# A change to a kernel

A Trainium2 kernel in raw Bass. Each change is traced through the code before it is run; then its result is given, and at the end why.

## The inputs

From the reference program:

~~~python
D_MODEL = 1024
BATCH = 1
SEQ = 256
DEPTH = 1
DEC_BATCH = 8
DEC_SEQ = 8
PAST_LEN = 2048
PAGE_SIZE = 128
HEAD_DIM = 64
N_Q_HEADS = 8
N_KV_HEADS = 2
GROUP = N_Q_HEADS // N_KV_HEADS
ATTN_WIDTH = N_Q_HEADS * HEAD_DIM
KV_WIDTH = N_KV_HEADS * HEAD_DIM
WINDOW = 128
ROPE_THETA = 500000.0
ROPE_DIM = HEAD_DIM // 4
CONV_WIDTH = D_MODEL - ATTN_WIDTH
CONV_K = 31
MIX_WIDTH = ATTN_WIDTH + CONV_WIDTH
IN_WIDTH = ATTN_WIDTH + 2 * KV_WIDTH + 2 * CONV_WIDTH
N_EXPERTS = 32
TOP_K = 4
D_FF = D_MODEL
SWIGLU_LIMIT = 7.0
SWIGLU_ALPHA = 1.702
MOE_BLOCK = 256
RMS_EPS = 1e-5
LN_EPS = 1e-5
kernel_name = "hymba_swa_sink_conformer_conv_moe_step"
_drawn_inputs = setup_inputs
def setup_inputs(seed: int = 0) -> dict:
    key = jax.random.key(seed)
    ks = jax.random.split(key, 24)
    f32 = jnp.float32
    nrm = lambda k, shape, s: jax.random.normal(k, shape, f32) * s
    return {
        "x_prompt": nrm(ks[0], (BATCH, SEQ, D_MODEL), 1.0),
        "x_sample": nrm(ks[1], (DEC_BATCH, DEC_SEQ, D_MODEL), 1.0),
        "cache_k": nrm(ks[2], (DEPTH, DEC_BATCH, WINDOW, N_KV_HEADS, HEAD_DIM), 1.0),
        "cache_v": nrm(ks[3], (DEPTH, DEC_BATCH, WINDOW, N_KV_HEADS, HEAD_DIM), 1.0),
        "state_conv": nrm(ks[4], (DEPTH, DEC_BATCH, CONV_K - 1, CONV_WIDTH), 0.5),
        "attn_norm_g": 1.0 + nrm(ks[5], (DEPTH, D_MODEL), 0.01),
        "w_in": nrm(ks[6], (DEPTH, D_MODEL, IN_WIDTH), D_MODEL ** -0.5),
        "attn_sinks": nrm(ks[7], (DEPTH, N_Q_HEADS), 0.5),
        "conv_w": nrm(ks[8], (DEPTH, CONV_K, CONV_WIDTH), CONV_K ** -0.5),
        "conv_b": nrm(ks[9], (DEPTH, CONV_WIDTH), 0.01),
        "conv_ln_g": 1.0 + nrm(ks[10], (DEPTH, CONV_WIDTH), 0.01),
        "conv_ln_b": nrm(ks[11], (DEPTH, CONV_WIDTH), 0.01),
        "w_out": nrm(ks[12], (DEPTH, MIX_WIDTH, D_MODEL), MIX_WIDTH ** -0.5),
        "ffn_norm_g": 1.0 + nrm(ks[13], (DEPTH, D_MODEL), 0.01),
        "router_w": nrm(ks[14], (DEPTH, D_MODEL, N_EXPERTS), D_MODEL ** -0.5),
        "router_b": nrm(ks[15], (DEPTH, N_EXPERTS), 0.01),
        "w1": nrm(ks[16], (DEPTH, N_EXPERTS, D_MODEL, 2 * D_FF), D_MODEL ** -0.5),
        "b1": nrm(ks[17], (DEPTH, N_EXPERTS, 2 * D_FF), 0.01),
        "w2": nrm(ks[18], (DEPTH, N_EXPERTS, D_FF, D_MODEL), D_FF ** -0.5),
        "b2": nrm(ks[19], (DEPTH, N_EXPERTS, D_MODEL), 0.01),
        "final_norm_g": 1.0 + nrm(ks[20], (D_MODEL,), 0.01),
    }
def setup_inputs(seed=0):
    import zlib
    import numpy as np
    out = dict(_drawn_inputs(seed))
    spreads = {}
    factors = {'attn_sinks': 8.0, 'b1': 8.0, 'b2': 8.0, 'final_norm_g': 5.882}
    for name, (base, spread) in spreads.items():
        noise = np.random.default_rng([zlib.crc32(name.encode()), seed]).standard_normal(out[name].shape)
        drawn = base * np.exp(spread * noise) if base else spread * noise
        out[name] = __import__('jax').numpy.asarray(drawn.astype(out[name].dtype))
    for name, factor in factors.items():
        out[name] = (out[name] * factor).astype(out[name].dtype)
    return out
~~~

## The kernel

This version passes the check below. Parts that the changes do not touch are left out, as marked.

~~~python
from contextlib import ExitStack
import concourse.bass as bass
from concourse import mybir
F32 = mybir.dt.float32
U32 = mybir.dt.uint32
I32 = mybir.dt.int32
ALU = mybir.AluOpType
ACT = mybir.ActivationFunctionType
AX = mybir.AxisListType
P = 128
D = 1024
KD = D // P
NT = 3
TOK = 320
TPAD = NT * P
PROMPT = 256
NB = 8
NS = 8
W = 128
HD = 64
G = 4
CW = 512
CJ = CW // P
TAPS = 31
CTX = TAPS - 1
E = 32
F = 1024
FT = F // P
SLOTS = 64
TOPK = 4
XB = 4
MAXB = 54
MAGIC = 1.5 * 2.0 ** 23
HALF = 0.5 - 1.0 / 128
ORDER = (2, 0, 1)
EPS = 1e-5
LIMIT = 7.0
ALPHA = 1.702
C_ID, C_UP, C_ONE, C_ROT, C_IS = 0, 128, 256, 384, 512
C_IM = 640
C_IE = C_IM + MAXB
C_TK = C_IE + E
C_PAD = C_TK + NT
C_S1 = C_PAD + NT + 1
C_SG = C_S1 + 1
C_E32 = C_SG + G
C_N = C_E32 + E + 1
C_SEL = C_N
C_PAIR = C_SEL + 3 * P
C_ALL = C_PAIR + P
A_COS, A_SIN = 0, TOK
A_CK = 2 * TOK
A_SK = A_CK + NT * 8
A_MP = A_SK + NT * 8
A_MS = A_MP + 2 * W
A_N = A_MS + 2 * 192
OUTS = 2 * (1 + NB) + 1 + NB
GROUPS = [(0, 4, 128, 0, 7), (1, 4, 128, 512, 1), (0, 4, 256, 1024, 3), (1, 4, 256, 2048, 5),
          (0, 2, 192, 3072, 0), (1, 2, 192, 3584, 2)]
GATE, LIN, MIX = 0, 1, 2
SWITCH = 24
def tables():
# ... lines 63 to 83 left out
    late = np.tile(np.arange(SLOTS) + 2 * P - TPAD, 2)[None, :]
# ... lines 85 to 88 left out
    pos = np.concatenate([np.arange(PROMPT), np.tile(2048 + np.arange(NS), NB)]).astype(np.float32)
# ... lines 90 to 92 left out
    scale = HD ** -0.5
# ... lines 94 to 112 left out
def hybrid_step(nc, x_prompt, x_sample, cache_k, cache_v, state_conv, attn_norm_g, w_in, attn_sinks,
# ... lines 114 to 116 left out
    with ExitStack() as ctx:
        def sb(name, shape, dt=F32):
            return ctx.enter_context(nc.sbuf_tensor(name, shape, dt))
        def sem(name):
            return ctx.enter_context(nc.semaphore(name))
        def bc(ap, n):
            return ap.unsqueeze(len(ap.shape)).to_broadcast([*ap.shape, n])
        WA = sb("WA", [P, 16384])
        WB = sb("WB", [P, 16384])
# ... lines 126 to 134 left out
        aS = W2[:, 1144:1144 + 4 * 304].rearrange("p (j b t) -> p j b t", j=CJ, b=NB)
        c2 = WA[:, 8192:12288]
        c3 = WA[:, 12288:16384]
        xn = c2[:, 0:3072].rearrange("p (i n) -> p i n", i=NT)
        qT = c2[:, 0:1024].rearrange("p (g t) -> p g t", g=G)
        qS = c2[:, 1024:1280].rearrange("p (b g t) -> p b g t", b=NB, g=G)
        yc = c2[:, 1280:2560].rearrange("p (j t) -> p j t", j=CJ)
        kcT = c2[:, 2560:3584].rearrange("p (b n) -> p b n", b=NB)
        kT = c2[:, 3584:3968]
        st_rows = c3[0:120, 2048:3072].rearrange("p (q n) -> p q n", q=2)
        cw_rows = c3[0:TAPS, 3072:3584]
        par_rows = c3[0:20, 3584:3712]
        gain_rows = c3[0:4, 3712:3968]
# ... lines 148 to 151 left out
        SALL = c3
        C = sb("C", [P, C_N])
        ident = C[:, C_ID:C_ID + P]
        ones = C[:, C_ONE:C_ONE + P]
        X = sb("X", [P, NT, D])
        XT = sb("XT", [P, KD, TPAD])
        mixT = XT
        M1 = sb("M1", [P, 2752])
        A = M1[:, 0:A_N]
        kv = M1[:, 1344:2112].rearrange("p (i n) -> p i n", i=NT)
        sg = M1[:, 2112:2752].rearrange("p (j t) -> p j t", j=2)
        H = [M1[:, 0:1024], M1[:, 1024:2048]]
# ... lines 164 to 166 left out
        par = sb("par", [P, 28])
# ... lines 168 to 172 left out
        small = sb("small", [P, 160])
        ssq, var, std, rstd = (small[:, 3 * n:3 * n + 3] for n in range(4))
        sinks8 = small[:, 136:144]
        idle, eps = small[:, 152:153], small[:, 153:154]
# ... lines 177 to 183 left out
        XTf = XT[:, :, :].rearrange("p k t -> p (k t)")
# ... lines 185 to 220 left out
        GT = M1[:, 2112:2112 + TPAD]
        PS = ctx.enter_context(nc.psum_tensor("PS", [P, 8, 512], F32))
        KVP = PS[:, 0:2, :].rearrange("p b n -> p (b n)")[:, 0:768].rearrange("p (i n) -> p i n", i=NT)
        consts_in, aconsts_in, rows_in, st_in = sem("consts_in"), sem("aconsts_in"), sem("rows_in"), sem("st_in")
        x_in = [sem(f"x_in{i}") for i in range(NT)]
        caches_in, late_in = sem("caches_in"), sem("late_in")
        ug_in = [sem(f"ug_in{c}") for c in range(4)]
# ... lines 228 to 230 left out
        tail_in = sem("tail_in")
        out_done, new_out, y_out = sem("out_done"), sem("new_out"), sem("y_out")
        h_out = [sem(f"h_out{i}") for i in range(NT)]
        names = ("pads rstd_ok xna_ok early_tp st_tp par_ok st_ok pad_ok ssq_ok ssqv_ok var_ok std_ok xn_ok xt_tp xt_v xt_a ug_done sg_ok a_ok "
                 "conv_ok kv_done kv_ok q_done rot_done rq_ok qT_ok krot_ok kT_tp kT_ok kc_tp kc_ok s_done s_evac nm_ok "
                 "exp_ok den_ok p_ok pa_ok pt_done pt_ok o_done o_ok ln1 xc_ok sq_ok ln2 lnv_ok lns_ok z_ok mixc_ok "
                 "ct_tp ct_ok op_done x2_ok ssq2_ok var2_ok std2_ok h_ok h_tp hT_ok hT_used lg_done lgs_ok d_ok ge_ok m_ok g_ok rk_done an_ok "
                 "res_done ohm_ok rhs_ok route_ok stab_ok tab_done tab_ok gt_tp gt_ok vec act pool").split()
        S = {n: sem(n) for n in names}
# ... lines 240 to 255 left out
        def load_w1(eng, u, e, chunks=range(4)):
            for c in chunks:
                src = w1_v[:, e, c, :] if isinstance(e, int) else \
                    w1_v[:, bass.ds(e, 1), c, :].rearrange("p o n -> p (o n)")
                eng.dma_start(w1buf[u][:, c], src).then_inc(w1_in[u][c], 16)
        def load_w2(eng, e, chunks=range(2)):
            for c in chunks:
                src = w2_v[:, e, c, :] if isinstance(e, int) else \
                    w2_v[:, bass.ds(e, 1), c, :].rearrange("p o n -> p (o n)")
                eng.dma_start(w2buf[:, 4 * c:4 * c + 4, :].rearrange("p k n -> p (k n)"), src).then_inc(w2_in[c], 16)
# ... lines 266 to 271 left out
        def rows_of(k):
            o = 256 * chunk_of(k) + k // 4
            return slice(o, o + 255, 2)
        def chunk_of(k):
            return 2 * (k % 2) + k // 2 % 2
        PT_ORDER = [(0, 0), (1, 0), (2, 0), (2, 1), (3, 0), (3, 1), (4, 0), (5, 0)]
        PT_BANK = [7, 1, 0, 2, 0, 2, 0, 2]
        PT_N = len(PT_ORDER)
        def pt_moves(n):
            g, kb = PT_ORDER[n]
            o, b = GROUPS[g][3], PT_BANK[n]
            if g < 4:
                return [(SALL[:, o + 512 * kb:o + 512 * kb + 512], PS[:, b, :])]
            return [(SALL[:, o:o + 256], PS[:, b, 0:256]), (SALL[0:64, o + 256:o + 512], PS[0:64, b, 256:512])]
        def turned_p(eng, copy, n):
            eng.wait_ge(S["pt_done"], n + 2 if n in (2, 4) else n + 1)
            for dst, src in pt_moves(n):
                last = copy(dst, src)
            return last
        OB = [(3, 4), (5, 6)]
        LATE = 7
        UG = [(0, 1), (2, 3), (4, 5), (7, 1)]
        block = ctx.enter_context(nc.Block())
        @block.sync
        def _(sp):
            for i in range(2):
                sp.dma_start(X[:, i, :], x_prompt[0, P * i:P * i + P, :]).then_inc(x_in[i], 16)
            sp.dma_start(X[0:64, 2, :], x_sample.rearrange("b t n -> (b t) n")).then_inc(x_in[2], 16)
            sp.dma_start(C[:, :], consts[:, 0:C_N]).then_inc(consts_in, 16)
            for t0, t1 in ((0, 16), (16, TAPS)):
                sp.dma_start(cw_rows[t0:t1, :], conv_w[0, t0:t1, :]).then_inc(st_in, 16)
            sp.dma_start(st_rows, state_conv[0].rearrange("b t n -> (b t) n").rearrange("(q p) n -> p q n", q=2)).then_inc(st_in, 16)
            for c in range(4):
                sp.dma_start(win[:, 2 * c:2 * c + 2, 768:1792], win_v[:, 2 * c:2 * c + 2, 768:1792]).then_inc(ug_in[c], 16)
            for c in range(2):
                sp.dma_start(win[:, 4 * c:4 * c + 4, 0:768], win_v[:, 4 * c:4 * c + 4, 0:768]).then_inc(qkv_in, 16)
            sp.dma_start(A, aconsts).then_inc(aconsts_in, 16)
            sp.dma_start(ck_rows, cache_k[0].rearrange("b w h d -> w b (h d)")).then_inc(caches_in, 16)
            sp.dma_start(cv_rows, cache_v[0].rearrange("b w h d -> w b (h d)")).then_inc(caches_in, 16)
# ... lines 311 to 325 left out
            sp.wait_ge(S["q_done"], 4)
            sp.wait_ge(S["ug_done"], CJ)
            load_w1(sp, 1, 1, range(3))
            sp.wait_ge(S["ct_ok"], 2)
# ... lines 330 to 349 left out
            for n in range(2):
                sp.dma_start(gfin2[64 * n:64 * n + 64, :], final_norm_g[512 * n:512 * n + 512].partition_broadcast(64))\
                    .then_inc(tail_in, 16)
            sp.dma_start(M1[:, 1536:2048], consts[:, C_SEL:C_ALL]).then_inc(tail_in, 16)
            sp.wait_ge(S["tab_ok"], 5)
            with sp.Fori(0, SWITCH // 2) as i:
# ... lines 356 to 383 left out
        def _(act):
            step = [0]
            def own(ins):
                step[0] += 1
                ins.then_inc(S["act"], 1)
                act.wait_ge(S["act"], step[0])
            for dst, src in rows:
                act.dma_start(dst, src).then_inc(rows_in, 16)
            act.wait_ge(S["pads"], 2)
            act.activation(idle, eps, ACT.Sqrt)
            for n, i in enumerate((0, 2)):
                act.wait_ge(x_in[i], 16)
                act.activation(XTf[:, 0:1024], X[:, i, :], ACT.Square, accum_out=ssq[:, i:i + 1]).then_inc(S["ssq_ok"], 1)
                act.wait_ge(S["ssq_ok"], n + 1)
            act.wait_ge(S["var_ok"], 1)
            act.activation(std, var, ACT.Sqrt).then_inc(S["std_ok"], 1)
            act.wait_ge(S["rstd_ok"], 1)
            act.activation(xn[:, 2, :], X[:, 2, :], ACT.Copy, scale=rstd[:, 2:3]).then_inc(S["xna_ok"], 1)
            act.wait_ge(S["early_tp"], 1)
            act.copy(par[:, :], PS[:, 7, 0:28]).then_inc(S["par_ok"], 1)
            act.wait_ge(S["par_ok"], 1)
            for k in range(1, KD, 2):
                act.wait_ge(S["xt_tp"], k + 1)
                act.activation(XT[:, k, :], PS[:, k, 0:TPAD], ACT.Copy, scale=par[:, k:k + 1]).then_inc(S["xt_a"], 1)
            act.wait_ge(S["st_tp"], 1)
            act.copy(cwT[:, :, :], PS[:, 4, 0:CJ * TAPS].rearrange("p (j t) -> p j t", j=CJ)).then_inc(S["par_ok"], 1)
            for j in range(CJ):
                act.copy(aS[:, j, :, 0:CTX],
                         PS[:, 2 + j // 2, 256 * (j % 2):256 * (j % 2) + 240].rearrange("p (b t) -> p b t", b=NB))\
                    .then_inc(S["st_ok"], 1)
            for j in range(CJ - 1):
                act.wait_ge(S["ug_done"], j + 1)
                if j >= 2:
                    act.wait_ge(S["a_ok"], j - 1)
                act.activation(sg[:, j % 2, :], PS[:, UG[j][1], 0:TOK], ACT.Sigmoid).then_inc(S["sg_ok"], 1)
            act.wait_ge(S["kv_done"], 1)
            act.copy(kv[:, :, :], KVP).then_inc(S["kv_ok"], 1)
            act.wait_ge(S["kc_tp"], 1)
            for n, bank in enumerate((1, 7)):
                last = act.copy(c2[:, 2560 + 512 * n:3072 + 512 * n], PS[:, bank, :])
            last.then_inc(S["kc_ok"], 1)
            act.wait_ge(S["kT_tp"], 1)
            act.copy(kT, PS[:, 0, 0:TPAD]).then_inc(S["kT_ok"], 1)
            for g in range(G):
                act.wait_ge(S["rot_done"], g + 1)
                act.copy(qT[:, g, :], PS[:, 3 + g, 0:PROMPT])
                act.copy(qS[:, :, g, :], PS[:, 3 + g, PROMPT:TOK].rearrange("p (b t) -> p b t", b=NB)).then_inc(S["qT_ok"], 1)
            def exps(g):
                h, R, K, o, _ = GROUPS[g]
                act.wait_ge(S["nm_ok"], g + 1)
                for r in range(R):
                    s = SALL[:, o + K * r:o + K * r + K]
                    act.activation(s, s, ACT.Exp, bias=nm[:, g, r:r + 1], accum_out=rs[:, g, r:r + 1])
                act.activation(sd[:, g, 0:R], sd[:, g, 0:R], ACT.Exp).then_inc(S["exp_ok"], 1)
            def norms(g):
                h, R, K, o, _ = GROUPS[g]
                act.wait_ge(S["den_ok"], g + 1)
                act.wait_ge(S["exp_ok"], g + 1)
                for r in range(R):
                    s = SALL[:, o + K * r:o + K * r + K]
                    last = act.activation(s, s, ACT.Copy, scale=den[:, g, r:r + 1])
                last.then_inc(S["pa_ok"], 1)
            def turned(n0, n1):
                for n in range(n0, n1):
                    turned_p(act, act.copy, n).then_inc(S["pt_ok"], 1)
            exps(0)
            exps(1)
# ... lines 451 to 455 left out
            exps(5)
            act.wait_ge(S["ug_done"], CJ)
            act.wait_ge(S["a_ok"], CJ - 2)
            act.activation(sg[:, 1, :], PS[:, UG[3][1], 0:TOK], ACT.Sigmoid).then_inc(S["sg_ok"], 1)
            turned(0, 2)
            norms(4)
            turned(2, 4)
            norms(5)
            act.wait_ge(S["o_done"], 2)
            act.copy(mixT[:, 0:G, 0:W], PS[:, LATE, :].rearrange("p (g t) -> p g t", g=G)).then_inc(S["o_ok"], 1)
            turned(4, 8)
            act.wait_ge(S["ct_tp"], 1)
# ... lines 468 to 504 left out
            with act.Fori(0, total) as m:
                act.wait_ge(g_ready, m + 1)
                act.activation(sig, gate, ACT.Sigmoid, scale=ALPHA).then_inc(sig_ready, 1)
                for c in range(2):
                    act.wait_ge(htp_ready, 2 * m + c + 1)
                    act.copy(hT[:, 2 * c:2 * c + 2], PS[:, c, 0:256].rearrange("p (s h t) -> p s h t", s=2, h=2))\
                        .then_inc(hT_ready, 1)
                act.wait_ge(w2_used[1], m + 1)
                act.copy(ysb, PS[:, MIX, :]).then_inc(y_ready, 1)
            act.activation(idle, ones[:, 0:1], ACT.Sqrt)
            act.wait_ge(acc_done, 1)
            act.activation(junk[:, 2, 0:512], PS[:, LATE, :], ACT.Square, accum_out=ssq[:, 2:3]).then_inc(fssq, 1)
            act.wait_ge(pair_done, 1)
            act.activation(std[:, 2:3], PS[:, GATE, 0:1], ACT.Sqrt, scale=1.0 / D, bias=eps).then_inc(fstd, 1)
            for i in range(2):
                act.wait_ge(acc_done, i + 2)
                act.activation(junk[:, i, :].rearrange("p (h n) -> p h n", h=2), PS[:, OB[i][0]:OB[i][0] + 2, :], ACT.Square,
                               accum_out=ssq[:, i:i + 1]).then_inc(fssq, 1)
                act.wait_ge(fssq, i + 2)
                act.activation(std[:, i:i + 1], ssq[:, i:i + 1], ACT.Sqrt, scale=1.0 / D, bias=eps).then_inc(fstd, 1)
        @block.tensor
        def _(pe):
            mm = nc.tensor.matmul
            tp = nc.tensor.transpose
            def keep_clock(n, bank):
                for _ in range(n):
                    mm(PS[:, bank, :], ident, b1q[:, :], start=True, stop=True)
            def turn_rows(n):
                if n:
                    pe.wait_ge(S["hT_ok"], 2 * n)
                for s in range(2):
                    pe.wait_ge(S["x2_ok"], 2 * n + s + 1)
                    for k in range(s, KD, 2):
                        last = tp(PS[:, s, P * (k // 2):P * (k // 2) + P], X[:, ORDER[n], rows_of(k)], ident)
                    last.then_inc(S["h_tp"], 1)
            def logits(n):
                o = E * ORDER[n]
                for s in range(2):
                    pe.wait_ge(S["hT_ok"], 2 * n + s + 1)
                    for k in range(s, KD, 2):
                        last = mm(PS[:, 2, o:o + E], hTr[:, k, :], rw[:, 2 * chunk_of(k) + k // 4, :], start=(k == 0), stop=(k == KD - 1))
                last.then_inc(S["lg_done"], 1)
            def turn_x():
                for k in range(4):
                    o = 256 * (k % 2) + k // 2
                    last = tp(PS[:, LIN, P * k:P * k + P], xg[:, o:o + 255:2], ident)
                last.then_inc(xtp_ready, 1)
            def combine(tiles):
                for i in tiles:
                    if i == 2:
                        last = mm(PS[:, LATE, :], back[:, 2 * P:3 * P], ysb, start=False, stop=True, skip_group_check=True)
                    else:
                        for n in range(2):
                            hp = slice(64 * n, 64 * n + 64)
                            last = mm(PS[:, OB[i][n], :], back[hp, P * i:P * i + P], ysb[hp, :], start=False, stop=True,
                                      skip_group_check=True)
                return last
            pe.wait_ge(x_in[0], 16)
            for _ in range(3):
                mm(PS[:, 7, :], X[:, 0, 0:P], X[:, 0, 0:512], start=True, stop=True)
            pe.wait_ge(consts_in, 16)
            pe.wait_ge(rows_in, 16 * 6)
            tp(PS[:, 7, 0:20], par_rows, ident[0:20, 0:20])
            for k in range(2):
                last = tp(PS[:, 7, 20 + 4 * k:24 + 4 * k], gain_rows[:, k::2], ident[0:4, 0:4])
            last.then_inc(S["early_tp"], 1)
            for _ in range(2):
                mm(PS[:, 6, :], X[:, 0, 0:P], X[:, 0, 0:512], start=True, stop=True)
            pe.wait_ge(S["xn_ok"], 2)
            pe.wait_ge(S["xna_ok"], 1)
            for k in range(KD):
                if k == 7:
                    pe.wait_ge(S["par_ok"], 1)
                for i in range(NT):
                    last = tp(PS[:, k, P * i:P * i + P], xn[:, i, P * k:P * k + P], ident)
                last.then_inc(S["xt_tp"], 1)
            pe.wait_ge(st_in, 16 * 3)
            pe.wait_ge(S["xt_v"], 3)
            pe.wait_ge(S["xt_a"], 2)
            for j in range(CJ):
                tp(PS[:, 4, TAPS * j:TAPS * (j + 1)], cw_rows[:, P * j:P * j + P], ident[0:TAPS, 0:TAPS])
            for j in range(CJ):
                for q in range(2):
                    o = 256 * (j % 2) + 120 * q
                    last = tp(PS[:, 2 + j // 2, o:o + 120], st_rows[:, q, P * j:P * j + P], ident[0:120, 0:120])
            last.then_inc(S["st_tp"], 1)
            def up_and_gate(j, k):
                for n, o in enumerate((768, 1280)):
                    last = mm(PS[:, UG[j][n], 0:TOK], win[:, k, o + P * j:o + P * j + P], XT[:, k, 0:TOK],
                              start=(k == 0), stop=(k == KD - 1))
                return last
            pe.wait_ge(S["xt_v"], KD // 2)
            pe.wait_ge(S["xt_a"], KD // 2)
            for j in range(CJ - 1):
                if j == 1:
                    pe.wait_ge(S["st_ok"], CJ)
                for k in range(KD):
                    if j == 0 and k % 2 == 0:
                        pe.wait_ge(ug_in[k // 2], 16)
                    last = up_and_gate(j, k)
                last.then_inc(S["ug_done"], 1)
            pe.wait_ge(qkv_in, 32)
            pe.wait_ge(S["a_ok"], 1)
            for i in range(NT):
                for k in range(KD):
                    last = mm(KVP[:, i, :], XT[:, k, P * i:P * i + P], win[:, k, 512:768], start=(k == 0), stop=(k == KD - 1))
            last.then_inc(S["kv_done"], 1)
            for g in range(G):
                pe.wait_ge(S["a_ok"], (2 + g) // 2 + 1)
                for k in range(KD):
                    for h in range(2):
# ... lines 616 to 625 left out
            for i in range(NT):
                last = tp(PS[:, 0, P * i:P * i + P], kv[:, i, 0:P], ident)
            last.then_inc(S["kT_tp"], 1)
            pe.wait_ge(S["a_ok"], CJ - 1)
            for g in range(G):
                pe.wait_ge(S["rq_ok"], min(g + 2, G))
                mm(PS[:, 3 + g, 0:TOK], ident, q_sb[:, g, :], start=True, stop=False)
                mm(PS[:, 3 + g, 0:TOK], C[:, C_ROT:C_ROT + P], rq_sb[:, g, :], start=False, stop=True).then_inc(S["rot_done"], 1)
            pe.wait_ge(S["qT_ok"], G)
            pe.wait_ge(S["kT_ok"], 1)
# ... lines 636 to 656 left out
            for k in range(KD):
                last = up_and_gate(CJ - 1, k)
            last.then_inc(S["ug_done"], 1)
            def conv_state():
                pe.wait_ge(S["s_evac"], 4)
                for j in range(CJ):
                    last = tp(PS[0:CTX, 5, P * j:P * j + P], aP[:, j, PROMPT:PROMPT + CTX], ident)
                last.then_inc(S["ct_tp"], 1)
                pe.wait_ge(S["an_ok"], CJ)
                for j in range(CJ):
                    last = tp(PS[0:64, 6, P * j:P * j + P], a_new[:, j, :], ident)
                last.then_inc(S["ct_tp"], 1)
            def turn_p(n):
# ... lines 670 to 673 left out
                else:
                    pe.wait_ge(S["pa_ok"], g + 1 if g < 2 else g - 1)
                if n < 4:
                    pe.wait_ge(S["s_evac"], n + 1 if n < 2 else n + 3)
                else:
                    pe.wait_ge(S["pt_ok"], n - 1)
# ... lines 680 to 688 left out
            def wait_turned(n):
                pe.wait_ge(S["pt_ok"], n + 1)
            def values(n, bank, first_kb, last_kb):
                g, kb = PT_ORDER[n]
                h, o = GROUPS[g][0], GROUPS[g][3]
                hp = slice(64 * h, 64 * h + 64)
                wait_turned(n)
                return mm(PS[hp, bank, :], kv[:, kb, P + 64 * h:P + 64 * h + 64], SALL[:, o + 512 * kb:o + 512 * kb + 512],
                          start=first_kb, stop=last_kb)
            def out_projection(i, ks, ns=range(2)):
                for n in ns:
                    for k in ks:
                        last = mm(PS[:, OB[i][n], :], mixT[:, k, P * i:P * i + P], wout[:, (k + G) % KD, 512 * n:512 * n + 512],
                                  start=(k == 0), stop=(k == KD - 1))
                return last
            def sample_projection(ks):
                for n in range(2):
                    if 0 in ks:
                        mm(PS[64 * n:64 * n + 64, LATE, :], ident[:, 0:64], X[:, 2, 512 * n:512 * n + 512], start=True, stop=False)
                for k in ks:
                    for n in range(2):
                        last = mm(PS[64 * n:64 * n + 64, LATE, :], mixT[:, k, PROMPT:TOK], wout[:, (k + G) % KD, 512 * n:512 * n + 512],
                                  start=False, stop=(k == KD - 1))
                return last
            def mean(js):
                for j in js:
                    pe.wait_ge(S["conv_ok"], j + 1)
                    last = mm(PS[:, 2, 0:TOK], ones, yc[:, j, :], start=(j == 0), stop=(j == CJ - 1))
                return last
# ... lines 718 to 782 left out
            def residual(i):
                for n in range(2):
                    last = mm(PS[:, OB[i][n], :], ident, X[:, i, 512 * n:512 * n + 512], start=True, stop=True)
                return last
# ... lines 787 to 875 left out
            for i in (2, 0, 1):
                combine([i]).then_inc(acc_done, 1)
                if i == 0:
                    pe.wait_ge(fssq, 1)
                    mm(PS[:, GATE, 0:1], pair, ssq[:, 2:3], start=True, stop=True).then_inc(pair_done, 1)
        @block.vector
        def _(dve):
            v = nc.vector
            step = [0]
            def own(ins):
                step[0] += 1
                ins.then_inc(S["vec"], 1)
                dve.wait_ge(S["vec"], step[0])
            v.memset(X[64:128, 2, :], 0.0).then_inc(S["pads"], 1)
            v.memset(eps, EPS).then_inc(S["pads"], 1)
            v.memset(aP[:, :, 0:CTX], 0.0).then_inc(S["pad_ok"], 1)
            dve.wait_ge(x_in[1], 16)
            v.scalar_tensor_tensor(XTf[:, 1024:2048], X[:, 1, :], 1.0, X[:, 1, :], ALU.mult, ALU.mult, accum_out=ssq[:, 1:2])\
                .then_inc(S["ssqv_ok"], 1)
            dve.wait_ge(S["ssqv_ok"], 1)
            dve.wait_ge(S["ssq_ok"], 2)
            v.tensor_scalar(var, ssq, 1.0 / D, EPS, ALU.mult, ALU.add).then_inc(S["var_ok"], 1)
            dve.wait_ge(S["std_ok"], 1)
            v.reciprocal(rstd, std).then_inc(S["rstd_ok"], 1)
            dve.wait_ge(S["rstd_ok"], 1)
            dve.wait_ge(x_in[0], 16)
            for i in range(2):
                v.tensor_scalar(xn[:, i, :], X[:, i, :], rstd[:, i:i + 1], None, ALU.mult).then_inc(S["xn_ok"], 1)
            dve.wait_ge(S["par_ok"], 1)
            for k in range(0, KD, 2):
                dve.wait_ge(S["xt_tp"], k + 1)
                v.tensor_scalar(XT[:, k, :], PS[:, k, 0:TPAD], par[:, k:k + 1], None, ALU.mult).then_inc(S["xt_v"], 1)
            dve.wait_ge(S["pad_ok"], 1)
            dve.wait_ge(S["par_ok"], 2)
            dve.wait_ge(S["st_ok"], CJ)
            ys = yc[:, :, PROMPT:TOK].rearrange("p j (b t) -> p j b t", b=NB)
            def gated(j):
                dve.wait_ge(S["sg_ok"], j + 1)
                up = UG[j][0]
                v.tensor_tensor(aP[:, j, CTX:CTX + PROMPT], PS[:, up, 0:PROMPT], sg[:, j % 2, 0:PROMPT], ALU.mult)
                v.tensor_tensor(aS[:, j, :, CTX:CTX + NS], PS[:, up, PROMPT:TOK].rearrange("p (b t) -> p b t", b=NB),
                                sg[:, j % 2, PROMPT:TOK].rearrange("p (b t) -> p b t", b=NB), ALU.mult).then_inc(S["a_ok"], 1)
            def taps(j, t0, t1):
                for t in range(t0, t1):
                    pin, sin = aP[:, j, t:t + PROMPT], aS[:, j, :, t:t + NS]
                    w = cwT[:, j, t:t + 1]
                    if t == 0:
                        bias = par[:, 8 + j:9 + j]
                        dve.wait_ge(S["a_ok"], j + 1)
                        v.tensor_scalar(yc[:, j, 0:PROMPT], pin, w, bias, ALU.mult, ALU.add).then_inc(conv_step[j], 1)
                        v.tensor_scalar(ys[:, j], sin, w, bias, ALU.mult, ALU.add).then_inc(conv_step[j], 1)
                    else:
                        dve.wait_ge(conv_step[j], 2 * t - 1)
                        v.scalar_tensor_tensor(yc[:, j, 0:PROMPT], pin, w, yc[:, j, 0:PROMPT], ALU.mult, ALU.add)\
                            .then_inc(conv_step[j], 1)
                        dve.wait_ge(conv_step[j], 2 * t)
                        v.scalar_tensor_tensor(ys[:, j], sin, w, ys[:, j], ALU.mult, ALU.add)\
                            .then_inc(S["conv_ok"] if t == TAPS - 1 else conv_step[j], 1)
            def rotated(g):
                dve.wait_ge(S["q_done"], g + 1)
                v.tensor_tensor(rq_sb[:, g, :], PS[:, 2 + g, 0:TOK], A[:, A_SIN:A_SIN + TOK], ALU.mult)
                v.tensor_tensor(q_sb[:, g, :], PS[:, 2 + g, 0:TOK], A[:, A_COS:A_COS + TOK], ALU.mult).then_inc(S["rq_ok"], 1)
            def scores(g):
# ... lines 939 to 944 left out
                else:
                    src = PS[:, bank, 0:R * K].rearrange("p (r k) -> p r k", r=R)
                    mask = A[:, A_MS:A_MS + 384].rearrange("p (r k) -> p r k", r=2)
                v.tensor_tensor(s, src, mask, ALU.add).then_inc(S["s_evac"], 1)
                dve.wait_ge(S["s_evac"], g + 1)
                own(v.tensor_reduce(mx[:, g, 0:R], s, AX.X, ALU.max))
                own(v.tensor_tensor(mx[:, g, 0:R], mx[:, g, 0:R], sinks[:, g, 0:R], ALU.max))
                v.tensor_tensor(sd[:, g, 0:R], sinks[:, g, 0:R], mx[:, g, 0:R], ALU.subtract)
                v.tensor_scalar(nm[:, g, 0:R], mx[:, g, 0:R], -1.0, None, ALU.mult).then_inc(S["nm_ok"], 1)
            def shares(g):
                h, R, K, o, bank = GROUPS[g]
                dve.wait_ge(S["exp_ok"], g + 1)
                own(v.tensor_tensor(den[:, g, 0:R], rs[:, g, 0:R], sd[:, g, 0:R], ALU.add))
                v.reciprocal(den[:, g, 0:R], den[:, g, 0:R]).then_inc(S["den_ok"], 1)
                if g in (2, 3):
                    s = SALL[:, o:o + R * K].rearrange("p (r k) -> p r k", r=R)
                    dve.wait_ge(S["den_ok"], g + 1)
                    v.tensor_tensor(s, s, bc(den[:, g, 0:R], K), ALU.mult).then_inc(S["p_ok"], 1)
# ... lines 963 to 966 left out
            gated(2)
            taps(0, 26, TAPS)
            taps(1, 0, 18)
            dve.wait_ge(aconsts_in, 16)
            rotated(0)
            dve.wait_ge(caches_in, 16 * 3)
            for n in range(4):
# ... lines 974 to 1010 left out
            dve.wait_ge(S["ln2"], CJ)
            v.tensor_scalar(sg[:, 0, :], PS[:, 0, 0:TOK], 1.0 / CW, EPS, ALU.mult, ALU.add).then_inc(S["lnv_ok"], 1)
            dve.wait_ge(S["lns_ok"], 1)
            own(v.reciprocal(sg[:, 1, :], sg[:, 0, :]))
# ... lines 1015 to 1018 left out
            def scored(n):
                i = ORDER[n]
                dve.wait_ge(S["lg_done"], n + 1)
                own(v.scalar_tensor_tensor(lg[:, i, :], PS[:, 2, E * i:E * i + E], rstd[:, i:i + 1], rb[:, :], ALU.mult, ALU.add))
# ... lines 1023 to 1043 left out
            def residual(n, s):
                i = ORDER[n]
                dve.wait_ge(S["op_done"], 2 * n + s + 1)
                cols = slice(512 * s, 512 * s + 512)
                if i == 2:
                    v.tensor_copy(X[0:64, i, cols], PS[64 * s:64 * s + 64, LATE, :]).then_inc(S["x2_ok"], 1)
                else:
                    v.tensor_tensor(X[:, i, cols], PS[:, OB[i][s], :], X[:, i, cols], ALU.add).then_inc(S["x2_ok"], 1)
            def gained(n, s):
                dve.wait_ge(S["h_tp"], 2 * n + s + 1)
                if n:
                    dve.wait_ge(S["lg_done"], n)
                v.tensor_tensor(hTr[:, s::2, :], PS[:, s, :].rearrange("p (k t) -> p k t", k=4), bc(par[:, 20 + s:28:2], P), ALU.mult)\
                    .then_inc(S["hT_ok"], 1)
            def root(n):
                i = ORDER[n]
                dve.wait_ge(S["ssq2_ok"], n + 1)
                v.tensor_scalar(var[:, i:i + 1], ssq[:, i:i + 1], 1.0 / D, EPS, ALU.mult, ALU.add).then_inc(S["var2_ok"], 1)
            def scale(n):
                i = ORDER[n]
                dve.wait_ge(S["std2_ok"], n + 1)
                own(v.reciprocal(rstd[:, i:i + 1], std[:, i:i + 1]))
            def normed(n):
                i = ORDER[n]
                if n == 2:
                    dve.wait_ge(h_out[ORDER[0]], 16)
                v.tensor_scalar(H[n % 2], X[:, i, :], rstd[:, i:i + 1], None, ALU.mult).then_inc(S["h_ok"], 1)
# ... lines 1071 to 1103 left out
            def per_choice(ap):
                return ap.unsqueeze(1).to_broadcast([P, TOPK, *ap.shape[1:]])
# ... lines 1106 to 1141 left out
            def part_of(ap, c):
                return ap.rearrange("p (j c s) -> p c j s", c=2, s=2)[:, c]
            def gain_x():
                v.tensor_tensor(xTe.rearrange("p (k s) -> p k s", k=KD), PS[:, LIN, :].rearrange("p (k s) -> p k s", k=KD),
                                bc(par[:, 20:28], SLOTS), ALU.mult).then_inc(xT_ready, 1)
# ... lines 1147 to 1180 left out
        def _(pool):
            g = nc.gpsimd
            pool.wait_ge(S["ug_done"], 1)
            for src, dst in ((cache_k, nk_s), (cache_v, nv_s)):
                pool.dma_start(dst[0, :, 0:W - NS].rearrange("b w h d -> b (w h d)"),
                               src[0, :, NS:W].rearrange("b w h d -> b (w h d)")).then_inc(out_done, 16)
            pool.dma_start(nc_s[0, :, 0:CTX - NS, :].rearrange("b t n -> b (t n)"),
                           state_conv[0, :, NS:CTX, :].rearrange("b t n -> b (t n)")).then_inc(out_done, 16)
            pool.wait_ge(aconsts_in, 16)
            pool.wait_ge(S["kv_ok"], 1)
            k4 = kv[:, :, 0:P].rearrange("p i (h d) -> p i h d", h=2)
            x1, x2 = k4[:, :, :, 0:8], k4[:, :, :, 8:16]
            cs, sn = (A[:, o:o + 24].rearrange("p (i d) -> p i d", i=NT).unsqueeze(2).to_broadcast([P, NT, 2, 8]) for o in (A_CK, A_SK))
            for n, (a, c) in enumerate(((x1, cs), (x2, sn), (x2, cs), (x1, sn))):
                g.tensor_tensor(krt[:, n], a, c, ALU.mult).then_inc(S["pool"], 1)
            pool.wait_ge(S["pool"], 4)
            g.tensor_tensor(x1, krt[:, 0], krt[:, 1], ALU.subtract).then_inc(S["pool"], 1)
            pool.wait_ge(S["pool"], 5)
            g.tensor_tensor(x2, krt[:, 2], krt[:, 3], ALU.add).then_inc(S["krot_ok"], 1)
            for j in range(CJ):
                pool.wait_ge(S["a_ok"], j + 1)
                g.tensor_copy(a_new[:, j, :].rearrange("p (b t) -> p b t", b=NB), aS[:, j, :, CTX:CTX + NS]).then_inc(S["an_ok"], 1)
            pool.wait_ge(out_done, 16 * 3)
            pool.sem_inc(turn, 1)
            for n, i in enumerate(ORDER):
                pool.wait_ge(S["h_ok"], n + 1)
                pool.dma_start(h_dram[P * i:P * i + P, :], H[n % 2]).then_inc(h_out[i], 16)
            for i in range(NT):
                pool.wait_ge(h_out[i], 16)
            hmax = pool.to_reg(2 * TOK - 1)
            def gather(column):
                g.indirect_dma_start(out=xg, out_offset=None, in_=h_halves,
                                     in_offset=bass.IndirectOffsetOnAxis(ap=column, axis=0),
                                     bounds_check=hmax, oob_is_err=False).then_inc(xg_ready, 16)
            pool.wait_ge(S["stab_ok"], 1)
            gather(stab[:, 0:1])
            pool.wait_ge(S["tab_ok"], 5)
            total = pool.value_load(cnt_i[0:1, 2 * E:2 * E + 1], min_val=E, max_val=MAXB - 2)
            pool.wait_ge(xg_ready, 16)
            pool.wait_ge(xtp_ready, 1)
            gather(stab[:, 1:2])
            with pool.Fori(0, total) as m:
                pool.wait_ge(xg_ready, 16 * m + 32)
                pool.wait_ge(xtp_ready, m + 2)
                pool.sem_inc(turn, 1)
                g.tensor_copy(gcol[:, :], stab[:, bass.ds(m + 2, 1)]).then_inc(turn, 1)
                pool.wait_ge(turn, 2 * m + 3)
                pool.sem_inc(pool_step, 1)
                gather(gcol[:, 0:1])
            pool.wait_ge(xg_ready, 16 * total + 32)
            pool.sem_inc(pool_step, 1)
_INS = ["x_prompt", "x_sample", "cache_k", "cache_v", "state_conv", "attn_norm_g", "w_in", "attn_sinks",
        "conv_w", "conv_b", "conv_ln_g", "conv_ln_b", "w_out", "ffn_norm_g", "router_w", "router_b",
        "w1", "b1", "w2", "b2", "final_norm_g"]
_OUTS = [(1, PROMPT, D), (NB, NS, D), (1, 1, W, 2, HD), (1, 1, W, 2, HD), (1, 1, CTX, CW),
         (1, NB, W, 2, HD), (1, NB, W, 2, HD), (1, NB, CTX, CW)]
def kernel(**inputs):
# ... lines 1238 to 1243 left out
    consts, aconsts = tables()
    for name, a in [*((n, inputs[n]) for n in _INS), ("consts", consts), ("aconsts", aconsts)]:
        a = _np.ascontiguousarray(a)
        arrays[f"in_{name}_dram"] = a
        args.append(nc.dram_tensor(f"in_{name}_dram", a.shape, _mybir.dt.from_np(a.dtype), kind="ExternalInput").ap())
    for i, shape in enumerate(_OUTS):
        args.append(nc.dram_tensor(f"out_{i}_dram", shape, F32, kind="ExternalOutput").ap())
    args.append(nc.dram_tensor("h_rows", (TPAD, D), F32, kind="Internal").ap())
# ... lines 1252 to 1255 left out
~~~

## The check

Each version is built for the chip and then run in the instruction-level simulator with its race detector on. The run must end, and the outputs must be finite and agree with the reference within bounds. A version can fail by a data race, a semaphore race, a deadlock, NaN or inf, wrong values, a read of memory that it has not written, or a refusal by the build. The simulator fills memory that was never written with NaN and refuses most reads of bytes that still belong to an earlier tile.

## Change 1, to the kernel above

~~~diff
--- before.py
+++ after.py
@@ -33,6 +33,8 @@
 MAGIC = 1.5 * 2.0 ** 23
 HALF = 0.5 - 1.0 / 128
 ORDER = (2, 0, 1)
+ARRIVE = (0, 2, 1)
+HEADC = 512
 EPS = 1e-5
 LIMIT = 7.0
 ALPHA = 1.702
@@ -135,7 +137,7 @@
         aS = W2[:, 1144:1144 + 4 * 304].rearrange("p (j b t) -> p j b t", j=CJ, b=NB)
         c2 = WA[:, 8192:12288]
         c3 = WA[:, 12288:16384]
-        xn = c2[:, 0:3072].rearrange("p (i n) -> p i n", i=NT)
+        rstd_row = c2[:, 0:TPAD].rearrange("p (i t) -> p i t", i=NT)
         qT = c2[:, 0:1024].rearrange("p (g t) -> p g t", g=G)
         qS = c2[:, 1024:1280].rearrange("p (b g t) -> p b g t", b=NB, g=G)
         yc = c2[:, 1280:2560].rearrange("p (j t) -> p j t", j=CJ)
@@ -221,7 +223,7 @@
         GT = M1[:, 2112:2112 + TPAD]
         PS = ctx.enter_context(nc.psum_tensor("PS", [P, 8, 512], F32))
         KVP = PS[:, 0:2, :].rearrange("p b n -> p (b n)")[:, 0:768].rearrange("p (i n) -> p i n", i=NT)
-        consts_in, aconsts_in, rows_in, st_in = sem("consts_in"), sem("aconsts_in"), sem("rows_in"), sem("st_in")
+        ident_in, consts_in, aconsts_in, rows_in, st_in = sem("ident_in"), sem("consts_in"), sem("aconsts_in"), sem("rows_in"), sem("st_in")
         x_in = [sem(f"x_in{i}") for i in range(NT)]
         caches_in, late_in = sem("caches_in"), sem("late_in")
         ug_in = [sem(f"ug_in{c}") for c in range(4)]
@@ -231,7 +233,7 @@
         tail_in = sem("tail_in")
         out_done, new_out, y_out = sem("out_done"), sem("new_out"), sem("y_out")
         h_out = [sem(f"h_out{i}") for i in range(NT)]
-        names = ("pads rstd_ok xna_ok early_tp st_tp par_ok st_ok pad_ok ssq_ok ssqv_ok var_ok std_ok xn_ok xt_tp xt_v xt_a ug_done sg_ok a_ok "
+        names = ("pads rstd_ok early_tp st_tp par_ok st_ok pad_ok ssq_ok ssqv_ok var_ok std_ok xt_tp rb_tp rb_ok xt_v ug_done sg_ok a_ok "
                  "conv_ok kv_done kv_ok q_done rot_done rq_ok qT_ok krot_ok kT_tp kT_ok kc_tp kc_ok s_done s_evac nm_ok "
                  "exp_ok den_ok p_ok pa_ok pt_done pt_ok o_done o_ok ln1 xc_ok sq_ok ln2 lnv_ok lns_ok z_ok mixc_ok "
                  "ct_tp ct_ok op_done x2_ok ssq2_ok var2_ok std2_ok h_ok h_tp hT_ok hT_used lg_done lgs_ok d_ok ge_ok m_ok g_ok rk_done an_ok "
@@ -290,19 +292,21 @@
             return last
         OB = [(3, 4), (5, 6)]
         LATE = 7
-        UG = [(0, 1), (2, 3), (4, 5), (7, 1)]
+        UG = [(6, 7), (2, 3), (4, 5), (7, 1)]
         block = ctx.enter_context(nc.Block())
         @block.sync
         def _(sp):
-            for i in range(2):
-                sp.dma_start(X[:, i, :], x_prompt[0, P * i:P * i + P, :]).then_inc(x_in[i], 16)
+            sp.dma_start(X[:, 0, :], x_prompt[0, 0:P, :]).then_inc(x_in[0], 16)
             sp.dma_start(X[0:64, 2, :], x_sample.rearrange("b t n -> (b t) n")).then_inc(x_in[2], 16)
-            sp.dma_start(C[:, :], consts[:, 0:C_N]).then_inc(consts_in, 16)
-            for t0, t1 in ((0, 16), (16, TAPS)):
-                sp.dma_start(cw_rows[t0:t1, :], conv_w[0, t0:t1, :]).then_inc(st_in, 16)
-            sp.dma_start(st_rows, state_conv[0].rearrange("b t n -> (b t) n").rearrange("(q p) n -> p q n", q=2)).then_inc(st_in, 16)
+            sp.dma_start(X[:, 1, :], x_prompt[0, P:2 * P, :]).then_inc(x_in[1], 16)
             for c in range(4):
+                if c == 3:
+                    for t0, t1 in ((0, 16), (16, TAPS)):
+                        sp.dma_start(cw_rows[t0:t1, :], conv_w[0, t0:t1, :]).then_inc(st_in, 16)
+                    sp.dma_start(st_rows, state_conv[0].rearrange("b t n -> (b t) n").rearrange("(q p) n -> p q n", q=2))\
+                        .then_inc(st_in, 16)
                 sp.dma_start(win[:, 2 * c:2 * c + 2, 768:1792], win_v[:, 2 * c:2 * c + 2, 768:1792]).then_inc(ug_in[c], 16)
+            sp.dma_start(C[:, P:C_N], consts[:, P:C_N]).then_inc(consts_in, 16)
             for c in range(2):
                 sp.dma_start(win[:, 4 * c:4 * c + 4, 0:768], win_v[:, 4 * c:4 * c + 4, 0:768]).then_inc(qkv_in, 16)
             sp.dma_start(A, aconsts).then_inc(aconsts_in, 16)
@@ -387,24 +391,27 @@
                 step[0] += 1
                 ins.then_inc(S["act"], 1)
                 act.wait_ge(S["act"], step[0])
+            act.dma_start(ident, consts[:, 0:P]).then_inc(ident_in, 16)
             for dst, src in rows:
                 act.dma_start(dst, src).then_inc(rows_in, 16)
             act.wait_ge(S["pads"], 2)
             act.activation(idle, eps, ACT.Sqrt)
-            for n, i in enumerate((0, 2)):
+            for n, i in enumerate(ARRIVE):
                 act.wait_ge(x_in[i], 16)
-                act.activation(XTf[:, 0:1024], X[:, i, :], ACT.Square, accum_out=ssq[:, i:i + 1]).then_inc(S["ssq_ok"], 1)
+                cols = 1024 if n < 2 else HEADC
+                act.activation(c2[:, 1024:1024 + cols], X[:, i, 0:cols], ACT.Square, accum_out=ssq[:, i:i + 1]).then_inc(S["ssq_ok"], 1)
+                if n == 2:
+                    act.wait_ge(S["var_ok"], 1)
                 act.wait_ge(S["ssq_ok"], n + 1)
-            act.wait_ge(S["var_ok"], 1)
-            act.activation(std, var, ACT.Sqrt).then_inc(S["std_ok"], 1)
-            act.wait_ge(S["rstd_ok"], 1)
-            act.activation(xn[:, 2, :], X[:, 2, :], ACT.Copy, scale=rstd[:, 2:3]).then_inc(S["xna_ok"], 1)
-            act.wait_ge(S["early_tp"], 1)
-            act.copy(par[:, :], PS[:, 7, 0:28]).then_inc(S["par_ok"], 1)
-            act.wait_ge(S["par_ok"], 1)
-            for k in range(1, KD, 2):
-                act.wait_ge(S["xt_tp"], k + 1)
-                act.activation(XT[:, k, :], PS[:, k, 0:TPAD], ACT.Copy, scale=par[:, k:k + 1]).then_inc(S["xt_a"], 1)
+                act.activation(std[:, i:i + 1], ssq[:, i:i + 1], ACT.Sqrt, scale=1.0 / D,
+                               bias=eps if n < 2 else var[:, i:i + 1]).then_inc(S["std_ok"], 1)
+                if n == 1:
+                    act.wait_ge(S["early_tp"], 1)
+                    act.copy(par[:, :], PS[:, 5, 0:28]).then_inc(S["par_ok"], 1)
+            act.wait_ge(S["rb_tp"], 2)
+            act.copy(rstd_row[:, 0::2, :], PS[:, 6, 0:2 * P].rearrange("p (i t) -> p i t", i=2)).then_inc(S["rb_ok"], 1)
+            act.wait_ge(S["rb_tp"], 3)
+            act.copy(rstd_row[:, 1, :], PS[:, 7, 0:P]).then_inc(S["rb_ok"], 1)
             act.wait_ge(S["st_tp"], 1)
             act.copy(cwT[:, :, :], PS[:, 4, 0:CJ * TAPS].rearrange("p (j t) -> p j t", j=CJ)).then_inc(S["par_ok"], 1)
             for j in range(CJ):
@@ -559,48 +566,56 @@
                             last = mm(PS[:, OB[i][n], :], back[hp, P * i:P * i + P], ysb[hp, :], start=False, stop=True,
                                       skip_group_check=True)
                 return last
-            pe.wait_ge(x_in[0], 16)
-            for _ in range(3):
-                mm(PS[:, 7, :], X[:, 0, 0:P], X[:, 0, 0:512], start=True, stop=True)
-            pe.wait_ge(consts_in, 16)
-            pe.wait_ge(rows_in, 16 * 6)
-            tp(PS[:, 7, 0:20], par_rows, ident[0:20, 0:20])
-            for k in range(2):
-                last = tp(PS[:, 7, 20 + 4 * k:24 + 4 * k], gain_rows[:, k::2], ident[0:4, 0:4])
-            last.then_inc(S["early_tp"], 1)
-            for _ in range(2):
-                mm(PS[:, 6, :], X[:, 0, 0:P], X[:, 0, 0:512], start=True, stop=True)
-            pe.wait_ge(S["xn_ok"], 2)
-            pe.wait_ge(S["xna_ok"], 1)
-            for k in range(KD):
-                if k == 7:
-                    pe.wait_ge(S["par_ok"], 1)
-                for i in range(NT):
-                    last = tp(PS[:, k, P * i:P * i + P], xn[:, i, P * k:P * k + P], ident)
+            def warm(n):
+                for _ in range(n):
+                    mm(PS[:, 6, 0:P], X[:, 0, 0:P], X[:, 0, 0:P], start=True, stop=True)
+            pe.wait_ge(ident_in, 16)
+            pe.wait_ge(S["pads"], 2)
+            for n, i in enumerate(ARRIVE):
+                pe.wait_ge(x_in[i], 16)
+                for k in range(KD):
+                    if i == 2:
+                        last = tp(PS[:, 4, 64 * k:64 * k + 64], X[0:64, i, P * k:P * k + P], ident[0:64, 0:64])
+                    else:
+                        last = tp(PS[:, 2 * i + k // 4, P * (k % 4):P * (k % 4) + P], X[:, i, P * k:P * k + P], ident)
                 last.then_inc(S["xt_tp"], 1)
-            pe.wait_ge(st_in, 16 * 3)
-            pe.wait_ge(S["xt_v"], 3)
-            pe.wait_ge(S["xt_a"], 2)
-            for j in range(CJ):
-                tp(PS[:, 4, TAPS * j:TAPS * (j + 1)], cw_rows[:, P * j:P * j + P], ident[0:TAPS, 0:TAPS])
-            for j in range(CJ):
-                for q in range(2):
-                    o = 256 * (j % 2) + 120 * q
-                    last = tp(PS[:, 2 + j // 2, o:o + 120], st_rows[:, q, P * j:P * j + P], ident[0:120, 0:120])
-            last.then_inc(S["st_tp"], 1)
+                if n == 1:
+                    pe.wait_ge(rows_in, 16 * 6)
+                    tp(PS[:, 5, 0:20], par_rows, ident[0:20, 0:20])
+                    for k in range(2):
+                        last = tp(PS[:, 5, 20 + 4 * k:24 + 4 * k], gain_rows[:, k::2], ident[0:4, 0:4])
+                    last.then_inc(S["early_tp"], 1)
+                else:
+                    warm(2)
+            for n, i in enumerate(ARRIVE):
+                pe.wait_ge(S["rstd_ok"], n + 1)
+                mm(PS[:, 6 + n // 2, P * (n % 2):P * (n % 2) + P], rstd[:, i:i + 1].to_broadcast([P, P]), ident, start=True, stop=True)\
+                    .then_inc(S["rb_tp"], 1)
+            def turn_state():
+                pe.wait_ge(st_in, 16 * 3)
+                pe.wait_ge(S["xt_v"], 2 * KD)
+                for j in range(CJ):
+                    tp(PS[:, 4, TAPS * j:TAPS * (j + 1)], cw_rows[:, P * j:P * j + P], ident[0:TAPS, 0:TAPS])
+                for j in range(CJ):
+                    for q in range(2):
+                        o = 256 * (j % 2) + 120 * q
+                        last = tp(PS[:, 2 + j // 2, o:o + 120], st_rows[:, q, P * j:P * j + P], ident[0:120, 0:120])
+                last.then_inc(S["st_tp"], 1)
             def up_and_gate(j, k):
                 for n, o in enumerate((768, 1280)):
                     last = mm(PS[:, UG[j][n], 0:TOK], win[:, k, o + P * j:o + P * j + P], XT[:, k, 0:TOK],
                               start=(k == 0), stop=(k == KD - 1))
                 return last
-            pe.wait_ge(S["xt_v"], KD // 2)
-            pe.wait_ge(S["xt_a"], KD // 2)
             for j in range(CJ - 1):
                 if j == 1:
                     pe.wait_ge(S["st_ok"], CJ)
                 for k in range(KD):
-                    if j == 0 and k % 2 == 0:
-                        pe.wait_ge(ug_in[k // 2], 16)
+                    if j == 0:
+                        if k == 6:
+                            turn_state()
+                        if k % 2 == 0:
+                            pe.wait_ge(ug_in[k // 2], 16)
+                        pe.wait_ge(S["xt_v"], 2 * k + 2)
                     last = up_and_gate(j, k)
                 last.then_inc(S["ug_done"], 1)
             pe.wait_ge(qkv_in, 32)
@@ -626,6 +641,7 @@
             for i in range(NT):
                 last = tp(PS[:, 0, P * i:P * i + P], kv[:, i, 0:P], ident)
             last.then_inc(S["kT_tp"], 1)
+            pe.wait_ge(consts_in, 16)
             pe.wait_ge(S["a_ok"], CJ - 1)
             for g in range(G):
                 pe.wait_ge(S["rq_ok"], min(g + 2, G))
@@ -889,22 +905,29 @@
             v.memset(X[64:128, 2, :], 0.0).then_inc(S["pads"], 1)
             v.memset(eps, EPS).then_inc(S["pads"], 1)
             v.memset(aP[:, :, 0:CTX], 0.0).then_inc(S["pad_ok"], 1)
-            dve.wait_ge(x_in[1], 16)
-            v.scalar_tensor_tensor(XTf[:, 1024:2048], X[:, 1, :], 1.0, X[:, 1, :], ALU.mult, ALU.mult, accum_out=ssq[:, 1:2])\
-                .then_inc(S["ssqv_ok"], 1)
+            v.memset(XT[:, :, TOK:TPAD], 0.0)
+            def inverse(n):
+                i = ARRIVE[n]
+                dve.wait_ge(S["std_ok"], n + 1)
+                v.reciprocal(rstd[:, i:i + 1], std[:, i:i + 1]).then_inc(S["rstd_ok"], 1)
+            inverse(0)
+            inverse(1)
+            i = ARRIVE[2]
+            dve.wait_ge(x_in[i], 16)
+            v.scalar_tensor_tensor(c2[:, 2048 + HEADC:3072], X[:, i, HEADC:1024], 1.0, X[:, i, HEADC:1024], ALU.mult, ALU.mult,
+                                   accum_out=small[:, 154:155]).then_inc(S["ssqv_ok"], 1)
             dve.wait_ge(S["ssqv_ok"], 1)
-            dve.wait_ge(S["ssq_ok"], 2)
-            v.tensor_scalar(var, ssq, 1.0 / D, EPS, ALU.mult, ALU.add).then_inc(S["var_ok"], 1)
-            dve.wait_ge(S["std_ok"], 1)
-            v.reciprocal(rstd, std).then_inc(S["rstd_ok"], 1)
-            dve.wait_ge(S["rstd_ok"], 1)
-            dve.wait_ge(x_in[0], 16)
-            for i in range(2):
-                v.tensor_scalar(xn[:, i, :], X[:, i, :], rstd[:, i:i + 1], None, ALU.mult).then_inc(S["xn_ok"], 1)
+            v.tensor_scalar(var[:, i:i + 1], small[:, 154:155], 1.0 / D, EPS, ALU.mult, ALU.add).then_inc(S["var_ok"], 1)
+            inverse(2)
             dve.wait_ge(S["par_ok"], 1)
-            for k in range(0, KD, 2):
-                dve.wait_ge(S["xt_tp"], k + 1)
-                v.tensor_scalar(XT[:, k, :], PS[:, k, 0:TPAD], par[:, k:k + 1], None, ALU.mult).then_inc(S["xt_v"], 1)
+            dve.wait_ge(S["xt_tp"], NT)
+            dve.wait_ge(S["rb_ok"], 2)
+            for k in range(KD):
+                v.scalar_tensor_tensor(XT[:, k, 0:PROMPT].rearrange("p (i t) -> p i t", i=2),
+                                       PS[:, k // 4:4:2, P * (k % 4):P * (k % 4) + P], par[:, k:k + 1], rstd_row[:, 0:2, :],
+                                       ALU.mult, ALU.mult).then_inc(S["xt_v"], 1)
+                v.scalar_tensor_tensor(XT[:, k, PROMPT:TOK], PS[:, 4, 64 * k:64 * k + 64], par[:, k:k + 1], rstd_row[:, 2, 0:64],
+                                       ALU.mult, ALU.mult).then_inc(S["xt_v"], 1)
             dve.wait_ge(S["pad_ok"], 1)
             dve.wait_ge(S["par_ok"], 2)
             dve.wait_ge(S["st_ok"], CJ)
@@ -967,6 +990,7 @@
             gated(2)
             taps(0, 26, TAPS)
             taps(1, 0, 18)
+            dve.wait_ge(consts_in, 16)
             dve.wait_ge(aconsts_in, 16)
             rotated(0)
             dve.wait_ge(caches_in, 16 * 3)
~~~

### Trace

1. The diff, hunk by hunk.
- Constants `ARRIVE = (0, 2, 1)` and `HEADC = 512`.
- `xn` (c2 0:3072) goes; `rstd_row` is c2 0:384 as [3, 128].
- Semaphore `ident_in` added; `xna_ok`, `xn_ok`, `xt_a` dropped; `rb_tp`, `rb_ok` added.
- `UG[0]` moves from banks (0, 1) to (6, 7).
- SP: X order 0, 2, 1; conv rows before win chunk 3; C without ident after win.
- ACT: loads ident; squares into c2 1024:2048; Sqrt per tile; par from bank 5; two copies into `rstd_row`; no XT evacuation.
- PE: raw X transposed into banks 0 to 4, par into bank 5, rstd broadcast in banks 6 and 7, `turn_state` inside j=0.
- PE: `consts_in` wait before rotation.
- DVE: XT pad memset, split sum for tile 1, reciprocal per tile, 16 products.
- DVE: `consts_in` wait before `rotated(0)`.

2. Early c2 use. ACT writes 1024:2048 twice and 1024:1536 once. Do these collide? Each trip has `act.wait_ge(S["ssq_ok"], n + 1)` after its square, so the earlier write has finished. DVE scratch is 2048+512 = 2560 up to 3072, disjoint from ACT's. Later owners are qT (0:1024), qS, yc (1280:2560) and kcT (2560:3584). DVE writes yc only after `std_ok` 3, which follows every square; ACT writes qT only after a PE chain that needs all 16 products. All scratch lies inside the old 3072 columns of xn.

3. Is the arithmetic of the split norm right? Tiles 0 and 2: `std = sqrt(ssq/1024 + eps)`. Tile 1: ACT sums columns 0:512 into `ssq[:,1]`, DVE sums 512:1024 into `small[:,154]`, var becomes that/1024 + EPS, and ACT uses var as bias. The total is the full mean square plus EPS once. `var_ok` and `ssq_ok` 3 are both awaited before the Sqrt. DVE waits `ssqv_ok` before reading the accumulator, which the Trainium skill's Vector page requires for a same-engine read of a fresh [P, 1] statistic. Printed columns idle 152 and eps 153 do not overlap 154; definitions in the omitted lines cannot be checked.

4. Uninitialised rows of tile 2? DVE zeroes `X[64:128, 2, :]` and increments pads; ACT and PE wait for pads 2. Rows 64:128 give ssq 0 and std sqrt(1e-5), so rstd is finite. This matters because the broadcast matmul sums over all 128 partitions, and a NaN times zero would spread.

5. Could the startup chain deadlock? ACT: square 0, `std_ok` 1; square 2, `std_ok` 2; waits `early_tp`; square 1; waits `var_ok`. PE reaches `early_tp` from ident, pads, x_in 0 and 2 and the six row loads alone; ACT issued ident and rows beforehand. DVE passes `inverse(0)`, `inverse(1)`, then produces `var_ok` after x_in 1 without needing par. Then `std_ok` 3, `rstd_ok` 3, `rb_tp` 3, `rb_ok` 2, products. No cycle.

6. Transposes by hand. i=0: k=0 to 3 in bank 0, 4 to 7 in bank 1. i=2: bank 4, 64 columns per k, 8*64 = 512. i=1: banks 2 and 3. `PS[:, k // 4:4:2, ...]` gives banks (0, 2) for k=0 and 3, (1, 3) for k=7, matching tiles 0 and 1. Input [64, 128] with `ident[0:64, 0:64]` gives [128, 64]. The DVE waits `xt_tp` 3, so all are complete.

7. Broadcast of rstd. lhsT is rstd repeated over 128 columns and rhs is ident, so out[m, n] = rstd[n]. n=0: tile 0 at bank 6 0:128; n=1: tile 2 at bank 6 128:256; n=2: tile 1 at bank 7. The second `start=True` in bank 6 clears bits, not data, by the Trainium skill's PSUM page. Both groups are single matmuls, so nothing needs the lost bits. ACT copies bank 6 into `rstd_row[:, 0::2]`, that is tiles 0 and 2 in the written order, then bank 7 into tile 1. The first copy may overlap PE's third matmul, but that writes bank 7 while ACT reads bank 6. Here the zero-step free dimension of the `rstd` operand is an ordinary element step.

8. The product operands. `scalar_tensor_tensor` takes one tensor from PSUM, one from SBUF, and a [P, 1] par pointer in SBUF; output [P, 2, 128] matches both inputs. One PSUM tensor input is the limit, and it is met. par comes from bank 5, columns 0:28, read after `early_tp`; PE's next bank 5 write is UG[2], behind `xt_v`, which DVE can raise only after `par_ok`.

9. Banks 6 and 7 in j=0. Does PE overwrite rstd before ACT copied it? At k=0 PE waits `xt_v` 2, and the first product sits behind `rb_ok` 2. Middle k=3 waits 8, last k=7 waits 16; two increments per k agree. The warm-up matmuls in bank 6 precede the broadcasts in PE order.

10. `turn_state` at k=6. It waits `xt_v` 16, so every DVE read of banks 0 to 4 is over before it writes banks 4, 2, 3. Open sums live in 6 and 7, so its flags do not touch them. Does PE block ACT here? ACT needs `st_tp`, whose inputs are st_in and DVE products only. Then `st_ok` 4 releases j=1 on banks 2 and 3, and bank 4 was read by ACT earlier in its FIFO.

11. Consequences of UG[0]. Sigmoid reads bank 7 and `gated(0)` bank 6 after `ug_done` 1. KV uses banks 0 and 1, whose DVE reads ended before `xt_v` 16; the `a_ok` 1 wait also puts reads of 6 and 7 before any kc transpose into bank 7. Rotation reaches bank 6 at g=3, after `a_ok` 3. The omitted query lines do not undo these earlier waits.

12. XT padding. Columns 320:384 are zeroed once by DVE without an increment. KV reads 256:384 for i=2. The memset precedes all 16 products on DVE's FIFO and PE waits `xt_v` 16 and then `a_ok` 1; the following DVE completions and waits stand between. The old columns were also zero.

13. Split constants. PE uses ident after `ident_in`; C_ROT after `consts_in`; ones and the rest later in PE order. DVE's C reads come after its new wait. Gpsimd's printed block reads no C, and ACT's printed use of ones is at the end, behind PE and DVE. conv and state rows still count st_in to 48; the ug_in chunks are unchanged.

14. Weighing. The riskiest new access is j=0 accumulating into banks 6 and 7 where the rstd broadcast sat; `dve.wait_ge(S["rb_ok"], 2)` with `pe.wait_ge(S["xt_v"], 2 * k + 2)` closes it. The next is `turn_state` into banks 2 to 4, closed by `xt_v` 16. No fault was found; what remains is unseen uses of dropped names or of small column 154. The forecast is a pass.

Verdict before the run: it passes the check (chance of passing: 90 in 100).

### Result

The version passed the check. It also gave the right result on a Trainium2 chip.

## Why change 1 passed

A near version failed with a data race:

~~~text
PsumBankConflict: PSUM bank conflict (core 0): Activation READ(PS) and the earlier PE WRITE(PS) both use PSUM bank 4, partitions 0-31, and nothing orders them: the earlier instruction is PE instruction #26 and engine Activation is only synchronized with PE instructions through #21.
Prior Instruction I-667 :  PE Matmult out=[dt.float32@PS_set+2176:[[4096, 128], [1, 128]]] in=[dt.float32@C_set:[[771, 128], [1, 128]], dt.float32@X_set+1536:[[3072, 128], [1, 128]]] start_tensor_calc=True stop_tensor_calc=True is_transpose=True tile_size=(128, 128) tile_position=(0, 0) 
[cut]
~~~

From that version to this one (the hunks that bear on the fault; 8 others are left out):

~~~diff
--- before.py
+++ after.py
@@ -408,9 +408,9 @@
                 if n == 1:
                     act.wait_ge(S["early_tp"], 1)
-                    act.copy(par[:, :], PS[:, 4, 384:412]).then_inc(S["par_ok"], 1)
+                    act.copy(par[:, :], PS[:, 5, 0:28]).then_inc(S["par_ok"], 1)
             act.wait_ge(S["rb_tp"], 2)
-            act.copy(rstd_row[:, 0::2, :], PS[:, 5::2, TPAD:TPAD + P]).then_inc(S["rb_ok"], 1)
+            act.copy(rstd_row[:, 0::2, :], PS[:, 6, 0:2 * P].rearrange("p (i t) -> p i t", i=2)).then_inc(S["rb_ok"], 1)
             act.wait_ge(S["rb_tp"], 3)
-            act.copy(rstd_row[:, 1, :], PS[:, 6, TPAD:TPAD + P]).then_inc(S["rb_ok"], 1)
+            act.copy(rstd_row[:, 1, :], PS[:, 7, 0:P]).then_inc(S["rb_ok"], 1)
             act.wait_ge(S["st_tp"], 1)
             act.copy(cwT[:, :, :], PS[:, 4, 0:CJ * TAPS].rearrange("p (j t) -> p j t", j=CJ)).then_inc(S["par_ok"], 1)
@@ -575,11 +575,14 @@
                 pe.wait_ge(x_in[i], 16)
                 for k in range(KD):
-                    last = tp(PS[:, k, P * i:P * i + P], X[:, i, P * k:P * k + P], ident)
+                    if i == 2:
+                        last = tp(PS[:, 4, 64 * k:64 * k + 64], X[0:64, i, P * k:P * k + P], ident[0:64, 0:64])
+                    else:
+                        last = tp(PS[:, 2 * i + k // 4, P * (k % 4):P * (k % 4) + P], X[:, i, P * k:P * k + P], ident)
                 last.then_inc(S["xt_tp"], 1)
                 if n == 1:
                     pe.wait_ge(rows_in, 16 * 6)
-                    tp(PS[:, 4, 384:404], par_rows, ident[0:20, 0:20])
+                    tp(PS[:, 5, 0:20], par_rows, ident[0:20, 0:20])
                     for k in range(2):
-                        last = tp(PS[:, 4, 404 + 4 * k:408 + 4 * k], gain_rows[:, k::2], ident[0:4, 0:4])
+                        last = tp(PS[:, 5, 20 + 4 * k:24 + 4 * k], gain_rows[:, k::2], ident[0:4, 0:4])
                     last.then_inc(S["early_tp"], 1)
                 else:
~~~

The weakest place is the early copy of the gains, `act.copy(par[:, :], PS[:, 5, 0:28])`. It waits only for `early_tp`, while PE goes straight on to transpose tile 1 without waiting for `par_ok`. Those transposes go to banks 2 and 3 (`2 * i + k // 4`), so nothing writes bank 5 during the copy. The next printed write there is `UG[2]`, behind `xt_v`, which DVE raises only after `par_ok`.

The near version kept the gains in `PS[:, 4, 384:412]` and transposed tile 1 into bank `k`. Its PE order gives 8 transposes, 2 warm-ups, 8 transposes and 3 gain transposes, so `early_tp` is #21, as the message says. Then k=4 of tile 1 is #26: input offset 1536 = 1024 + 512, output 2176 = 4·512 + 128. The message does not name the line of the Activation read, but the par copy is the printed Activation read of bank 4 that waits only for `early_tp`, which is PE #21.

The columns are disjoint (128:256 against 384:412). The deciding rule is the Trainium skill's PSUM page: two engines in the same bank and quadrant collide at any address, unless ordered. The message applies it. The chip run of this version was right; the near version on the chip was not run.

The trace in hindsight. No step's conclusion is false here, but two details are. Step 1 puts the load of C after win, while the code issues it between the win columns 768:1792 and the win columns 0:768. Step 10 says that `st_tp` needs `st_in` and the DVE products only, while PE reaches `turn_state` after k=0 to 5 and so also waits for `ug_in` 0 to 2; the printed SP code issues those loads without a wait, so no cycle follows. Step 8 decided it: gains in bank 5, whose next write is `UG[2]`, "behind `xt_v`". Step 6 supplies the other half, tile 1 in banks 2 and 3. Step 14 ranked banks 6 and 7 as riskier, but step 8 had closed the place where the near version broke. Step 7's zero-step `rstd` operand was asserted without a page; the pass on simulator and chip settles that this use works. Steps 3, 11 and 13 rested partly on left-out lines (definitions in `small`, query matmuls, DVE's reads of `C`); the simulator pass shows no fault there, and the chip run gave the right result.

To carry over. When a change packs early results into shared PSUM banks, list each bank's next writer on PE between the increment that releases a reader and the wait that covers that reader's completion; separate columns of one bank do not separate the engines.
